# A change to a kernel

A Trainium2 kernel in Tile. Each change is traced through the code before it is run; then its result is given, and at the end why.

## The inputs

From the reference program:

~~~python
D_MODEL = 2048
BATCH = 1
SEQ = 256
DEPTH = 2
N_A_LAYERS = (DEPTH + 1) // 2
N_B_LAYERS = DEPTH - N_A_LAYERS
RET_HEADS = 8
RET_DK = D_MODEL // RET_HEADS
RET_DV = 2 * RET_DK
RET_VDIM = RET_HEADS * RET_DV
RET_CHUNK = 128
ROPE_BASE = 10000.0
GN_EPS = 1e-5
ATT_HEADS = 16
ATT_DH = D_MODEL // ATT_HEADS
MOBA_BLOCK = 256
MOBA_TOPK = 3
MOBA_QCHUNK = 16
REL_BUCKETS = 32
REL_MAX_DIST = 1024
D_FF = 4 * D_MODEL
PLE_DIM = 256
RMS_EPS = 1e-6
NEG_INF = -1e30
kernel_name = "yoco_retention_moba_hybrid"
_drawn_inputs = setup_inputs
def setup_inputs(seed: int = 0) -> dict:
    key = jax.random.key(seed)
    ks = jax.random.split(key, 20)
    f32 = jnp.float32
    def normal(k, shape, fan_in):
        return jax.random.normal(k, shape, f32) * (fan_in ** -0.5)
    def gain(k, shape):
        return 1.0 + 0.02 * jax.random.normal(k, shape, f32)
    ret_cols = 2 * D_MODEL + 2 * RET_VDIM
    return {
        "x": jax.random.normal(ks[0], (BATCH, SEQ, D_MODEL), f32),
        "p": jax.random.normal(ks[1], (DEPTH, BATCH, SEQ, PLE_DIM), f32),
        "ret_norm_g": gain(ks[2], (N_A_LAYERS, D_MODEL)),
        "ret_w_in": normal(ks[3], (N_A_LAYERS, D_MODEL, ret_cols), D_MODEL),
        "ret_w_out": normal(ks[4], (N_A_LAYERS, RET_VDIM, D_MODEL), RET_VDIM),
        "kv_norm_g": gain(ks[5], (D_MODEL,)),
        "w_kv": normal(ks[6], (D_MODEL, 2 * D_MODEL), D_MODEL),
        "att_norm_g": gain(ks[7], (N_B_LAYERS, D_MODEL)),
        "att_w_q": normal(ks[8], (N_B_LAYERS, D_MODEL, D_MODEL), D_MODEL),
        "att_w_o": normal(ks[9], (N_B_LAYERS, D_MODEL, D_MODEL), D_MODEL),
        "rel_bias": 0.5 * jax.random.normal(ks[10], (REL_BUCKETS, ATT_HEADS), f32),
        "mlp_norm_g": gain(ks[11], (DEPTH, D_MODEL)),
        "mlp_w_up": normal(ks[12], (DEPTH, D_MODEL, D_FF), D_MODEL),
        "mlp_w_down": normal(ks[13], (DEPTH, D_FF, D_MODEL), D_FF),
        "ple_norm_g": gain(ks[14], (DEPTH, D_MODEL)),
        "ple_w_up": normal(ks[15], (DEPTH, PLE_DIM, D_MODEL), PLE_DIM),
        "ple_w_gate": normal(ks[16], (DEPTH, D_MODEL, D_MODEL), D_MODEL),
        "final_norm_g": gain(ks[17], (D_MODEL,)),
    }
def setup_inputs(seed=0):
    import zlib
    import numpy as np
    out = dict(_drawn_inputs(seed))
    spreads = {}
    factors = {'kv_norm_g': 8.0,
     'att_norm_g': 8.0,
     'mlp_norm_g': 2.77,
     'ple_norm_g': 42.32,
     'final_norm_g': 8.08}
    for name, (base, spread) in spreads.items():
        noise = np.random.default_rng([zlib.crc32(name.encode()), seed]).standard_normal(out[name].shape)
        drawn = base * np.exp(spread * noise) if base else spread * noise
        out[name] = __import__('jax').numpy.asarray(drawn.astype(out[name].dtype))
    for name, factor in factors.items():
        out[name] = (out[name] * factor).astype(out[name].dtype)
    return out
~~~

## The kernel

This version passes the check below. Parts that the changes do not touch are left out, as marked.

~~~python
import math
from itertools import zip_longest
import numpy as np
import concourse.bacc as bacc
import concourse.bass as bass
import concourse.tile as tile
from concourse import mybir
from concourse.bass_utils import run_bass_kernel_spmd
F32 = mybir.dt.float32
F32R = mybir.dt.float32r
I32 = mybir.dt.int32
AF = mybir.ActivationFunctionType
ALU = mybir.AluOpType
AX = mybir.AxisListType
P = 128
S = 256
D = 2048
KD = D // P
DEPTH = 2
RH, RDK, RDV = 8, 256, 512
RV = RH * RDV
AH, DH = 16, 128
GH = 4
FF = 4 * D
FH = FF // 2
PD = 256
RMS_EPS = 1e-6
GN_EPS = 1e-5
NEG = -1e30
UC = 1024
LEAD = 4
LOOK = 4
SOON = 3
HOLD = 4
WARM = 9
FILL = 5
BR = 32
UPLEAD = 6
FAST = (3, 5, 7, 9, 11, 13)
MLP_ORDER = range(16)
RET_FAST = range(10, 16)
RET_ORDER = (0, 1, 2, 10, 3, 11, 4, 12, 5, 13, 6, 14, 7, 15, 8, 9)
RAWS = 3
RING = 3
G_RET, G_MLP0, G_PLE0, G_KV, G_ATT, G_MLP1, G_PLE1, G_FIN = range(8)
def order_a(tiles, per, lead):
    out = [(n, u) for u in range(per) for n in range(lead)]
    return out + [(n, u) for n in range(lead, tiles) for u in range(per)]
def pack(units):
    u = units.reshape(-1, 2, P, UC).transpose(0, 2, 1, 3)
    return u
def cut_a(w, lead):
    k, n = w.shape
    per, tiles = k // UC, n // P
    u = w.reshape(per, 8, P, tiles, P).transpose(3, 0, 2, 1, 4)
    u = u.reshape(tiles, per, P, UC)
    return np.stack([u[a, b] for a, b in order_a(tiles, per, lead)])
def cut_b(w):
    k, n = w.shape
    u = w.reshape(k // 256, 2, P, n // 512, 512).transpose(3, 0, 2, 1, 4)
    return u.reshape(-1, P, UC)
def cut_s(w):
    u = w.reshape(-1, 2, P, 2, 512).transpose(0, 1, 3, 2, 4).reshape(-1, 4, P, 512)[:, [0, 3, 2, 1]]
    return u.reshape(-1, 2, 2, P, 512).transpose(0, 1, 3, 2, 4).reshape(-1, P, UC)
def cut_d(w):
    u = w.reshape(4, 4, P, 2, 2, P).transpose(0, 3, 2, 4, 1, 5)
    return u.reshape(-1, P, UC)
class Core:
    def __init__(self, nc, tc, pools, io):
        self.nc, self.tc, self.io = nc, tc, io
        self.cp, self.wp, self.sp, self.pp = pools
        self.units, self.slots, self.tasks = [], [], {}
        self.pairs, self.prep, self.loaded, self.spent = [], [], 0, 0
    def begin(self, src, pair):
        s = {"first": len(self.units), "pair": len(self.pairs)}
        self.pairs.append({"src": src, "pair": pair})
        self.slots.append(s)
        return s
    def unit(self, src, j, mm):
        i = len(self.units)
        if j % 2 == 0:
            self.begin(src, j // 2)
        s = self.slots[-1]
        if i > 1:
            self.prep.append((i - (SOON if i < 12 + SOON else LOOK), lambda: self.narrow(s, j % 2)))
        self.units.append(lambda: mm(s["h"][:, j % 2], s["l"][:, j % 2]))
        return i
    def at(self, i, fn):
        self.tasks.setdefault(i, []).append(fn)
    def load(self, p):
        t = p["raw"] = self.wp.tile([P, 2, UC], F32, name="raw", tag="raw", bufs=RAWS)
        self.nc.sync.dma_start(t, self.io[p["src"]][p["pair"]])
    def loads(self):
        while self.loaded < min(len(self.pairs), self.spent + RAWS):
            self.load(self.pairs[self.loaded])
            self.loaded += 1
    def operand(self, s):
        for n in "hl":
            s[n] = self.wp.tile([P, 2, UC], F32R, name=f"w{n}", tag=f"w{n}", bufs=RING)
    def narrow(self, s, u):
        raw = self.pairs[s["pair"]]["raw"]
        if u == 0:
            self.operand(s)
        self.split(s["h"][:, u], s["l"][:, u], raw[:, u])
        self.spent += u
    def wide(self, s, src, n):
        self.operand(s)
        h, l = (s[x].rearrange("p a b -> p (a b)")[:, :n] for x in "hl")
        self.split(h, l, src.rearrange("p a b -> p (a b)")[:, :n])
    def run(self):
        for fn in self.tasks.pop(-1, []):
            fn()
        self.prep.reverse()
        for i, mm in enumerate(self.units):
            self.loads()
            while self.prep and self.prep[-1][0] <= i:
                self.prep.pop()[1]()
                self.loads()
            mm()
            for fn in self.tasks.pop(i, []):
                fn()
        while self.tasks:
            for fn in self.tasks.pop(min(self.tasks)):
                fn()
    def steps(self, i, gen, each=1):
        if not next(gen, True):
            self.at(i + 1, lambda: self.more(i + 1, gen, each))
    def more(self, i, gen, each):
        for _ in range(each):
            if next(gen, True):
                return
        self.at(i + 1, lambda: self.more(i + 1, gen, each))
    def bank(self, name, tag="mm", bufs=4):
        return self.pp.tile([P, 512], F32, name=name, tag=tag, bufs=bufs)
    def aux(self, name):
        return self.bank(name, "aux", 2)
    def slot(self, name, shape=(P, 512), dt=F32):
        return self.sp.tile(list(shape), dt, name=name, tag="s")
    def small(self, name):
        return self.slot(name, (P, S))
    def mm_a(self, ps, wh, wl, rhs, first, last, turned=False):
        mm = self.nc.tensor.matmul
        cut = [slice(k * P, (k + 1) * P) for k in range(8)]
        for low in (True, False) if turned else (False, True):
            for k, c in enumerate(cut):
                end = last and k == 7 and low != turned
                if low:
                    mm(ps[:, S:], wl[:, c], rhs[k][:, :S], start=False, stop=end)
                else:
                    mm(ps, wh[:, c], rhs[k], start=first and k == 0, stop=end)
    def phase_a(self, name, src, base, tiles, per, lead, rhs, evac):
        banks = {}
        for j, (n, u) in enumerate(order_a(tiles, per, lead)):
            def mm(wh, wl, n=n, u=u):
                if u == 0:
                    banks[n] = self.bank(f"{name}{n}", *(("y", 2) if 4 <= n < lead else ()))
                self.mm_a(banks[n], wh, wl, [rhs(u * 8 + k) for k in range(8)], u == 0, u == per - 1, u % 2 == 1)
            i = self.unit(src, base + j, mm)
            if u == per - 1:
                self.at(i, lambda n=n, i=i: self.steps(i, evac(n, banks.pop(n))))
    def phase_d(self, name, src, rhs, evac):
        banks = {}
        for u in range(4):
            for v in range(2):
                def mm(wh, wl, u=u, v=v):
                    m = self.nc.tensor.matmul
                    for n in (2 * v, 2 * v + 1):
                        if u == 0:
                            banks[n] = self.bank(f"{name}{n}")
                        ps = banks[n]
                        for j in range(4):
                            c, x = slice((4 * (n % 2) + j) * P, (4 * (n % 2) + j + 1) * P), rhs(4 * u + j)
                            m(ps, wh[:, c], x, start=u + j == 0, stop=False)
                            m(ps[:, S:], wl[:, c], x[:, :S], start=False, stop=u == 3 and j == 3)
                            if u + v + n == 0 and j == 1:
                                self.idle(FILL)
                i = self.unit(src, 2 * u + v, mm)
                if u == 3:
                    for n in (2 * v, 2 * v + 1):
                        self.at(i, lambda n=n, i=i: self.steps(i, evac(n, banks.pop(n))))
    def mm_b(self, ps, wh, wl, x, t, j, first, last):
        mm = self.nc.tensor.matmul
        c, a, b = slice(j * 512, (j + 1) * 512), slice(t * P, (t + 1) * P), slice(S + t * P, S + (t + 1) * P)
        mm(ps, x[:, a], wh[:, c], start=first, stop=False)
        mm(ps, x[:, a], wl[:, c], start=False, stop=False)
        mm(ps, x[:, b], wh[:, c], start=False, stop=last)
    def phase_b(self, name, src, base, per, rhs, evac):
        banks = []
        for u in range(per):
            def mm(wh, wl, u=u):
                if u == 0:
                    banks.extend(self.bank(f"{name}{t}_") for t in range(2))
                for j in range(2):
                    for t in range(2):
                        self.mm_b(banks[t], wh, wl, rhs(2 * u + j), t, j, u + j == 0, u == per - 1 and j == 1)
            i = self.unit(src, base + u, mm)
        self.at(i, lambda: evac(banks))
        return i
    def project(self, name, src, base, per, rhs, evac):
        for c in range(KD // 4):
            b = len(self.units)
            self.phase_b(f"{name}{c}_", src, base + c * per, per, rhs, lambda banks, c=c, i=b + per - 1: evac(c, banks, i))
    def split(self, dst_h, dst_l, src):
        self.nc.scalar.copy(dst_h, src)
        self.nc.vector.tensor_sub(dst_l, src, dst_h.bitcast(F32))
    def fold(self, dst, ps):
        self.nc.scalar.copy(dst, ps[:, :S])
        self.nc.vector.tensor_add(dst, dst, ps[:, S:])
    def scaled(self, n, g, src):
        t = self.slot(f"x{g}_{n}", dt=F32R)
        gs = self.g[:, g, n:n + 1]
        self.nc.scalar.activation(t[:, :S], src, AF.Copy, scale=gs)
        self.nc.vector.scalar_tensor_tensor(t[:, S:], src, gs, t[:, :S].bitcast(F32), op0=ALU.mult, op1=ALU.subtract)
        return t
    def scaled2(self, n, g, src):
        out = []
        for b in range(2):
            t = self.slot(f"x{g}_{n + b}", dt=F32R)
            out.append((t, src[:, b * S:(b + 1) * S], self.g[:, g, n + b:n + b + 1]))
        for t, x, gs in out:
            self.nc.scalar.activation(t[:, :S], x, AF.Copy, scale=gs)
        for t, x, gs in out:
            self.nc.vector.scalar_tensor_tensor(t[:, S:], x, gs, t[:, :S].bitcast(F32), op0=ALU.mult, op1=ALU.subtract)
        return [t for t, _, _ in out]
    def square(self, c):
        if c == 0:
            self.ssq = self.cp.tile([P, 2, KD // 4], F32, name="ssq", tag="ssq", bufs=2)
        for t in range(2):
            self.nc.scalar.activation(self.slot("sq"), self.h[c][:, t], AF.Square, accum_out=self.ssq[:, t, c:c + 1])
    def turn(self, c, a):
        ps = self.aux("xt")
        for b in range(2):
            for t in range(2):
                o, f = 2 * b + t, 2 * a + b
                self.nc.tensor.transpose(ps[:, o * P:(o + 1) * P], self.h[c][:, t, f * P:(f + 1) * P], self.ident)
        return ps
    def drip(self, c, when, gain):
        self.square(c)
        for a, i in enumerate(when):
            def first(a=a, i=i):
                ps = self.turn(c, a)
                def second():
                    n = 4 * c + 2 * a
                    self.xx[n], self.xx[n + 1] = self.scaled2(n, gain, ps)
                self.at(i + 1, second)
            self.at(i, first)
    def finish(self, c, i, gains):
        self.square(c)
        st = {}
        def turn():
            for a in range(2):
                st[a] = self.turn(c, a)
        def split(f, g, xs):
            n, b = 4 * c + f, f % 2
            xs[n] = self.scaled(n, g, st[f // 2][:, b * S:(b + 1) * S])
# ... lines 256 to 260 left out
    def rsqrt(self, dst, src, eps, n, scale=1.0):
        v = self.nc.vector
        a = self.cp.tile([P, n], F32, name="rs_a", tag="rs_a", bufs=2)
        y = self.cp.tile([P, n], F32, name="rs_y", tag="rs_y", bufs=2)
        w = self.cp.tile([P, n], F32, name="rs_w", tag="rs_w", bufs=2)
        v.tensor_scalar(a, src, scale, eps, op0=ALU.mult, op1=ALU.add)
        v.tensor_single_scalar(y.bitcast(I32), a.bitcast(I32), 1, ALU.logical_shift_right)
        v.tensor_scalar(y.bitcast(I32), y.bitcast(I32), -1, 0x5F3759DF, op0=ALU.mult, op1=ALU.add)
        for c in (3.0, 12.0, 768.0):
            v.tensor_mul(w, y, y)
            v.tensor_mul(w, w, a)
            v.scalar_tensor_tensor(y, w, c, y, op0=ALU.subtract, op1=ALU.mult)
        if dst is None:
            return y
        v.tensor_scalar_mul(dst, y, -1.0 / 8192.0)
    def stats_a(self):
        m = self.cp.tile([P, 2], F32, name="ms", tag="ms", bufs=2)
        self.nc.vector.reduce_sum(m, self.ssq, axis=AX.X)
        self.nc.vector.tensor_scalar_mul(m, m, 1.0 / D)
        self.rn = self.cp.tile([P, 2], F32, name="rn", tag="rn", bufs=2)
        self.rsqrt(self.rn, m, RMS_EPS, 2)
    def spread(self, r):
        ps = self.aux("rb")
        for t in range(2):
            self.nc.tensor.matmul(ps[:, t * P:(t + 1) * P], r[:, t:t + 1].to_broadcast([P, P]), self.ident, start=True, stop=True)
        rb = self.cp.tile([P, S], F32, name="rb", tag="rb", bufs=1)
        self.nc.scalar.copy(rb, ps[:, :S])
        return rb
    def stats_b(self):
        self.rb = self.spread(self.rn)
    def start(self):
        nc, cp, io = self.nc, self.cp, self.io
        self.g = cp.tile([P, 8, KD], F32, name="g")
        nc.scalar.dma_start(self.g, io["gains"])
        warm = cp.tile([P, 2], F32, name="warm")
        nc.vector.memset(warm, 0.0)
        nc.scalar.activation(warm, warm, AF.Silu)
        self.warm(WARM)
        self.h = [cp.tile([P, 2, 512], F32, name=f"h{c}") for c in range(KD // 4)]
        self.xt = [self.slot("xt", (P, 2, S)) for _ in range(KD // 2)]
        raw = self.wp.tile([P, 2, UC], F32, name="raw0", tag="raw", bufs=RAWS)
        first = io["ret_in"][0]
        dma = nc.sync.dma_start
        def load_x(q):
            dma(self.xt[q], io["xt"][:, 2 * q:2 * q + 2])
# ... lines 306 to 313 left out
        raw2 = self.pairs[1]["raw"] = self.wp.tile([P, 2, UC], F32, name="raw2", tag="raw", bufs=RAWS)
# ... lines 315 to 322 left out
        self.ident = cp.tile([P, P], F32, name="ident")
# ... lines 324 to 326 left out
        self.xx = {}
# ... lines 328 to 343 left out
    def warm(self, n):
        self.zero = self.slot("zero", dt=F32R)
        self.nc.vector.memset(self.zero.bitcast(F32), 0.0)
        self.idle(n)
    def idle(self, n):
        ps = self.bank("warm", "y", 2)
        for _ in range(n):
            self.nc.tensor.matmul(ps, self.zero[:, :P], self.zero, start=True, stop=True)
    def start_x(self, n):
        self.xx[n] = self.scaled(n, G_RET, self.xt[n // 2][:, n % 2])
    def load_h(self, c):
        self.nc.sync.dma_start(self.h[c], self.io["xn"][:, :, c * 512:(c + 1) * 512])
    def rot_tables(self):
        r = self.rb[:, None, :].to_broadcast([P, 2, S])
        self.nc.vector.tensor_mul(self.cs, self.cs, r)
    def rotate(self, raw, name):
        v = self.nc.vector
        t1, t2 = self.slot(name + "c", (P, 2, S)), self.slot(name + "s", (P, 2, S))
# ... lines 362 to 373 left out
    def retention(self):
        nc = self.nc
        mm = nc.tensor.matmul
        x, ot = {}, {}
        first = len(self.units)
# ... lines 379 to 386 left out
        for hd in range(RH):
            b, st = len(self.units), {}
            def dec(st=st, hd=hd):
                st["dec"] = self.slot("dec", (P, 384))
                nc.sync.dma_start(st["dec"], self.io["decay"][hd])
            self.at(b, dec)
            def evac_qk(n, ps, st=st, hd=hd):
                nm = "qk"[n // 2]
                if n % 2 == 0:
                    st[nm + "r"] = self.slot(nm + "r", (P, 2, S))
                self.fold(st[nm + "r"][:, n % 2], ps)
                yield
                if n % 2:
                    for _ in range(0 if hd else 8):
                        yield
                    st[nm] = self.rotate(st.pop(nm + "r"), nm)
# ... lines 403 to 425 left out
            def evac_v(banks, st=st):
                st["v"] = self.natural(banks, self.rn)
            self.phase_b(f"v{hd}_", "ret_in", hd * 24 + 8, KD // 2, lambda k: self.xx[k], evac_v)
            def values(st=st):
# ... lines 430 to 439 left out
                mv = self.cp.tile([P, 2, 2], F32, name="mv", tag="mv", bufs=2)
                for t in range(2):
                    bs = self.cp.tile([P, 6], F32, name="bs", tag="bs", bufs=2)
                    nc.vector.bn_stats(bs, ys[t])
                    nc.vector.bn_aggr(mv[:, t], bs)
                r = self.cp.tile([P, 2], F32, name="gr", tag="gr", bufs=2)
# ... lines 446 to 452 left out
            def evac_g(banks, st=st):
                for t in range(2):
                    gs = self.slot("gs")
                    nc.scalar.activation(gs, banks[t], AF.Silu, scale=self.rn[:, t:t + 1])
                    nc.vector.tensor_mul(gs, gs, st["y"][t])
                    st["y"][t] = gs
            self.phase_b(f"g{hd}_", "ret_in", hd * 24 + 16, KD // 2, lambda k: self.xx[k], evac_g)
            def turn(q, c, st=st):
                ps = self.aux("tr")
                for a in range(2):
                    for t in range(2):
                        nc.tensor.transpose(ps[:, (2 * a + t) * P:(2 * a + t + 1) * P], st["y"][t][:, (c + a) * P:(c + a + 1) * P], self.ident)
                yield
                if q in RET_FAST:
                    z = self.slot("z")
                    nc.scalar.copy(z, ps)
                    ps = z
                    yield
                parts = [self.block(x, ot, 2 * q, ps[:, :S], q in RET_FAST), self.block(x, ot, 2 * q + 1, ps[:, S:], False)]
                if q in RET_FAST:
                    parts.append(self.combine(x, q, ps))
                yield from self.both(parts)
            for c in range(2):
                self.at(b + 25 + c, lambda c=c, q=2 * hd + c, i=b + 25 + c, turn=turn: self.steps(i, turn(q, 2 * c)))
        for g in range(2):
            self.sweep(f"ret_out{g}_", "ret_out", g * RV // 256, RET_ORDER, RET_FAST, x, g, ((1, 2), (3, 4)) if g else ((3, 4), (5, 6)), G_MLP0)
    def add(self, gains):
        def evac(c, banks, i):
            for t in range(2):
                self.nc.vector.tensor_add(self.h[c][:, t], self.h[c][:, t], banks[t])
            self.finish(c, i, gains)
        return evac
    def natural(self, banks, r):
        hi, lo = [], []
        for t in range(2):
            a, b = self.slot("vh", dt=F32R), self.slot("vl", dt=F32R)
            sc = r[:, t:t + 1]
            self.nc.scalar.activation(a, banks[t], AF.Copy, scale=sc)
            self.nc.vector.scalar_tensor_tensor(b, banks[t], sc, a.bitcast(F32), op0=ALU.mult, op1=ALU.subtract)
            hi.append(a)
            lo.append(b)
        return hi, lo
    def both(self, gens):
        for _ in zip_longest(*gens):
            yield
    def block(self, x, st, k, src, half):
        if half:
            if st.get("c") is None:
                st["c"] = self.slot("ac", (P, 4, P), F32R)
                h, l = st["c"][:, 0], st["c"][:, 1]
            else:
                h, l = st["c"][:, 2], st["c"][:, 3]
                st["c"] = None
            src = src[:, :P]
            x[k, 0] = h, l
        else:
            z = self.slot("a", dt=F32R)
            h, l = z[:, :S], z[:, S:]
            for t in range(2):
                x[k, t] = z[:, t * P:(t + 1) * P], z[:, S + t * P:S + (t + 1) * P]
        self.nc.scalar.copy(h, src)
        yield
        self.nc.vector.tensor_sub(l, src, h.bitcast(F32))
        yield
    def combine(self, x, q, src):
        v = self.nc.vector
        z = src.rearrange("p (b c) -> p b c", b=4)
        f = self.slot("sf", (P, 4, P))
        v.tensor_sub(f[:, 0:2], z[:, 0::3], z[:, 1:2].to_broadcast([P, 2, P]))
        v.tensor_add(f[:, 2], f[:, 1], z[:, 0])
        v.tensor_sub(f[:, 3], z[:, 2], f[:, 2])
        yield
        h, l = self.slot("sh", dt=F32R), self.slot("sl", dt=F32R)
        f = f.rearrange("p a b -> p (a b)")
        self.nc.scalar.copy(h, f)
        yield
        self.nc.vector.tensor_sub(l, f, h.bitcast(F32))
        for n, name in enumerate(("S3", "S1", "S2", "S4")):
            x[q, name] = h[:, n * P:(n + 1) * P], l[:, n * P:(n + 1) * P]
        yield
    def sweep(self, name, src, first, order, fast, x, g, when, gain, rows=None):
        banks, left = {}, {}
        tags = {"P1": "y", "P5": "y", "Q6": "aux", "Q7": "aux"}
        def add(s, ops):
            for bank, _, _ in ops:
                left[bank] = left.get(bank, 0) + 1
            def mm():
                h, l = (s[n].rearrange("p a (b c) -> p (a b) c", b=2) for n in "hl")
                m = self.nc.tensor.matmul
                for bank, which, j in ops:
                    start = bank not in banks
                    if start:
                        banks[bank] = self.bank(f"{name}{bank}_", *((tags[bank], 2) if bank in tags else ()))
                    left[bank] -= 1
                    ps, (xh, xl) = banks[bank], x[which]
                    m(ps, xh, h[:, j], start=start, stop=False)
                    m(ps, xh, l[:, j], start=False, stop=False)
                    m(ps, xl, h[:, j], start=False, stop=left[bank] == 0)
            self.units.append(mm)
            return len(self.units) - 1
        for n, q in enumerate(order):
            a, b, due = 2 * q, 2 * q + 1, self.slots[-1 if n else -2]["first"]
            s = self.begin(src, first + q)
            if q in fast:
                add(s, [("C01", (q, "S4"), 1), ("C00", (b, 0), 2), ("P1", (a, 0), 0)])
                t = {"first": len(self.units), "pair": s["pair"]}
                self.slots.append(t)
                e = add(t, [("P5", (q, "S1"), 0), ("Q6", (q, "S2"), 1), ("C10", (b, 1), 2), ("Q7", (q, "S3"), 3)])
                self.prep.append((due, lambda s=s, t=t: self.sums(s, t)))
                self.prep.append((due, lambda s=s: self.corner(s)))
                self.prep.append((s["first"], lambda t=t: self.wide(t, t["t"], 2 * UC)))
            else:
                for r in range(2):
                    i = add(s, [(f"C{r}{c}", (k, r), j) for c, ks in ((0, ((a, 0), (b, 2))), (1, ((a, 3), (b, 1)))) for k, j in ks])
                self.prep.append((due, lambda s=s: self.whole(s)))
        last = when is not None and g == 1
        self.at(i - 1, lambda: self.collect(banks, g, 0, rows))
        self.at(i, lambda: self.collect(banks, g, 1, rows))
        for fn, u in zip(self.shared(banks, g, rows), (e + 1, e + 2) + ((i, i) if last else (i + 1, i + 2))):
            self.at(u, fn)
        if when is not None:
            def end():
                for c in range(2):
                    self.drip(2 * g + c, [i + k for k in when[c]], gain)
            self.at(i if last else i + 2, end)
    def accumulate(self, h, src, t, rows, sign=1):
        v = self.nc.vector
        if rows:
            c = t if sign > 0 else 2 + t
            v.scalar_tensor_tensor(h, src, rows["r2"][:, c:c + 1], h, op0=ALU.mult, op1=ALU.add)
        else:
            (v.tensor_add if sign > 0 else v.tensor_sub)(h, h, src)
    def collect(self, banks, g, t, rows):
        for c in range(2):
            self.accumulate(self.h[2 * g + c][:, t], banks[f"C{t}{c}"], t, rows)
    def shared(self, banks, g, rows):
        v = self.nc.vector
        z = {}
        def into(t, c, src, sign=1):
            self.accumulate(self.h[2 * g + c][:, t], src, t, rows, sign)
        def one():
            z["q"], z["u"] = self.slot("q"), self.slot("u")
            self.nc.scalar.copy(z["q"], banks["P1"])
            into(0, 0, z["q"])
        def two():
            v.tensor_sub(z["q"], z["q"], banks["Q6"])
            v.tensor_add(z["u"], z["q"], banks["P5"])
            into(0, 1, z["u"], -1)
        def three():
            v.tensor_add(z["q"], z["q"], banks["Q7"])
            into(1, 0, z["q"])
        def four():
            v.tensor_add(z["q"], z["q"], banks["P5"])
            into(1, 1, z["q"], -1)
        return [one, two, three, four]
    def whole(self, s):
        self.wide(s, self.pairs[s["pair"]]["raw"], 2 * UC)
        self.spent += 1
    def corner(self, s):
        self.wide(s, self.pairs[s["pair"]]["raw"], 3 * UC // 2)
        self.spent += 1
    def sums(self, s, t):
        v = self.nc.vector
        t["t"] = self.wp.tile([P, 2, UC], F32, name="tsum", tag="tsum")
        r, o = (z.rearrange("p a (b c) -> p (a b) c", b=2) for z in (self.pairs[s["pair"]]["raw"], t["t"]))
        v.tensor_add(o[:, 0::3], r[:, 0:2], r[:, 3:4].to_broadcast([P, 2, 512]))
        v.tensor_add(o[:, 1], o[:, 0], r[:, 1])
        v.tensor_add(o[:, 2], o[:, 1], r[:, 2])
    def mlp(self, layer, gains):
        nc = self.nc
        v = nc.vector
        st = {}
        b = len(self.units)
        def rows():
            st["r2"] = self.cp.tile([P, 4], F32, name="r2", tag="r2", bufs=2)
            v.tensor_mul(st["r2"][:, :2], self.rn, self.rn)
            v.tensor_scalar_mul(st["r2"][:, 2:], st["r2"][:, :2], -1.0)
        self.at(b + 4, self.stats_a)
        self.at(b + 6, rows)
        x, pair = {}, {}
        for half in range(2):
            def evac_up(n, ps, half=half):
                q = n // 2
                if n % 2 == 0:
                    pair[q] = self.slot("t", (P, 2, S))
                t = pair[q][:, n % 2]
                self.fold(t, ps)
                yield
                v.scalar_tensor_tensor(t, t, 0.0, t, op0=ALU.max, op1=ALU.mult)
                parts = []
                if n % 2:
                    z = pair.pop(q)
                    if q in FAST:
                        parts.append(self.combine(x, q, z.rearrange("p a b -> p (a b)")))
                        next(parts[0])
                yield
                yield from self.both([self.block(x, st, n, t, q in FAST and n % 2 == 0)] + parts)
            self.phase_a(f"up{half}_", f"mlp_up{layer}", half * 64, 32, 2, 1 if half else UPLEAD, lambda k: self.xx[k], evac_up)
            for g in range(2):
                when = (((2, 3), (5, 7)) if g else ((3, 4), (5, 6))) if half else None
                self.sweep(f"dn{half}{g}_", f"mlp_dn{layer}", (half * 2 + g) * FH // 256, MLP_ORDER, FAST, x, g, when, gains[0], st)
    def ple(self, layer, gains):
        nc = self.nc
        b = len(self.units)
        st = {"up": {}}
        def hold():
            self.xx = {}
        self.at(b + 2, lambda: st.update(x=self.xx))
        self.at(b + 11, hold)
        def load_p():
            st["p"] = self.slot("p", (P, 2, S))
            nc.sync.dma_start(st["p"], self.io["pt"][layer])
        def split_p():
            st["ph"], st["pl"] = self.slot("ph", (P, 2, S), F32R), self.slot("pl", (P, 2, S), F32R)
            self.split(st["ph"], st["pl"], st.pop("p"))
        self.at(b - 10, load_p)
        self.at(b - 6, split_p)
        for c in range(4):
            def mm(wh, wl, c=c):
                for t in range(2):
                    ps = self.bank(f"pu{c}_{t}")
                    for j in range(2):
                        x = st["ph"][:, j, t * P:(t + 1) * P], st["pl"][:, j, t * P:(t + 1) * P]
                        w = wh[:, j * 512:(j + 1) * 512], wl[:, j * 512:(j + 1) * 512]
                        for n, (a, b) in enumerate(((0, 0), (0, 1), (1, 0))):
                            nc.tensor.matmul(ps, x[a], w[b], start=j + n == 0, stop=j == 1 and n == 2)
                    st["up"][c, t] = self.slot(f"pu{c}_{t}")
                    nc.scalar.copy(st["up"][c, t], ps)
            self.unit(f"ple_up{layer}", c, mm)
        self.at(b + 4, self.stats_a)
        def evac(c, banks, i):
            rn = self.rn
            def gate(t):
                s = self.slot("gt")
                nc.scalar.activation(s, banks[t], AF.Sigmoid, scale=rn[:, t:t + 1])
                nc.vector.tensor_mul(s, s, st["up"][c, t])
                nc.vector.tensor_add(self.h[c][:, t], self.h[c][:, t], s)
            def rest():
                gate(1)
                self.finish(c, i + 1, gains)
            gate(0)
            self.at(i + 1, rest)
        if gains != [G_FIN]:
            self.project(f"gt{layer}_", f"ple_gate{layer}", 0, KD // 2, lambda k: st["x"][k], evac)
            return
        self.last(st, f"ple_gate{layer}")
    def last(self, st, src):
        nc = self.nc
        per, hold = KD // 2, HOLD
        b = len(self.units)
        fin = {"ssq": {}}
        def gains():
            for c in range(4):
                fin["g", c] = self.slot(f"gf{c}")
                row = self.io["gfin"]
                nc.sync.dma_start(fin["g", c], bass.AP(tensor=row.tensor, offset=row.offset + c * 512, ap=[[0, P], [1, 512]]))
        self.at(b, gains)
        def flip():
            for c in range(4):
                nc.vector.tensor_scalar_mul(fin["g", c], fin["g", c], -1.0 / 8192.0)
        self.at(b + 4, flip)
        def gate(c, t, bank, cuts=1):
# ... lines 715 to 717 left out
            if c == 0:
                fin["ssq"][t] = self.cp.tile([P, 4 + t], F32, name=f"fssq{t}")
# ... lines 720 to 724 left out
                nc.vector.tensor_mul(s[:, p], s[:, p], st["up"][c, t][:, p])
                nc.vector.tensor_add(h[:, p], h[:, p], s[:, p])
                nc.scalar.activation(self.slot("sq")[:, p], h[:, p], AF.Square, accum_out=fin["ssq"][t][:, c + i:c + i + 1])
            if cuts == 1:
                nc.vector.tensor_mul(h, h, fin["g", c])
        def evac(c, banks, i):
            if c == 0:
                fin["rn"] = self.rn
            for t in range(2):
                gate(c, t, banks[t])
        for c in range(3):
            self.phase_b(f"gl{c}_", src, c * per, per, lambda k: st["x"][k], lambda banks, c=c: evac(c, banks, 0))
        banks, held = [], []
        def mm(wh, wl, u):
            if u == 0:
                banks.extend(self.bank(f"gl3_{t}_") for t in range(2))
            held.append((u, wh, wl))
            if per - hold <= u < per - 1:
                return
            for t in range(2):
                for v, h, l in held:
                    for j in range(2):
                        self.mm_b(banks[t], h, l, st["x"][2 * v + j], t, j, v + j == 0, v == per - 1 and j == 1)
                if u == per - 1:
                    if t:
                        gate(3, 1, banks[1], 2)
                        for c in (0, 2, 3):
                            scale(0, c)
                        norm(1)
                        for c in (0, 1, 3, 2):
                            scale(1, c)
                    else:
                        gate(3, 0, banks[0])
                        norm(0)
            held.clear()
        def norm(t):
            m = self.cp.tile([P, 1], F32, name=f"fm{t}")
            nc.vector.reduce_sum(m, fin["ssq"][t], axis=AX.X)
            fin["r", t] = self.rsqrt(None, m, RMS_EPS, 1, 1.0 / D)
        def scale(t, c):
            r = fin["r", t]
            h = self.h[c][:, t]
            if (t, c) == (1, 3):
                nc.vector.scalar_tensor_tensor(h, h, r, fin["g", c], op0=ALU.mult, op1=ALU.mult)
            elif c == 0:
                nc.vector.tensor_scalar_mul(h, h, r)
            else:
                nc.scalar.activation(h, h, AF.Copy, scale=r)
            q = nc.scalar if (t, c) == (1, 2) else nc.sync
            q.dma_start(self.io["out"][t * P:(t + 1) * P, c * 512:(c + 1) * 512], h)
        for u in range(per):
            self.unit(src, 3 * per + u, lambda wh, wl, u=u: mm(wh, wl, u))
    def bias_rows(self, i):
        nc, cp, io = self.nc, self.cp, self.io
        st = {}
        def load():
            st["rb"] = cp.tile([33, AH], F32, name="relb")
            nc.vector.memset(st["rb"][32:33], NEG)
            nc.sync.dma_start(st["rb"][:32], io["rel_bias"])
            st["oh"] = self.slot("oh", (33, 384))
            nc.sync.dma_start(st["oh"], io["onehot"])
        def rows():
            ps = self.aux("bv")
            nc.tensor.matmul(ps[:AH, :384], st["rb"], st["oh"], start=True, stop=True)
            st["bv"] = self.slot("bv", (AH, 384))
            nc.vector.tensor_copy(st["bv"], ps[:AH, :384])
        def store():
            nc.scalar.dma_start(io["bvec"], st["bv"][:, None, :].to_broadcast([AH, BR, 384]))
# ... lines 793 to 795 left out
    def attention(self):
        nc = self.nc
        mm = nc.tensor.matmul
        first = len(self.units)
# ... lines 800 to 802 left out
        def q_scale():
            sc["s"] = self.cp.tile([P, 2], F32, name="qs")
            nc.vector.tensor_scalar_mul(sc["s"], self.rn, DH ** -0.5)
        self.at(first + 8, q_scale)
        self.ot = {}
        for g in range(AH // GH):
            b, st = len(self.units), {}
            def table(st=st, g=g):
                st["T"] = []
                bv = self.io["bvec"]
                for j in range(0, GH, 2):
                    t = self.slot("T", (P, 2, S))
                    for q in range(0, P, BR):
                        src = bass.AP(tensor=bv.tensor, offset=bv.offset + (g * GH + j) * BR * 384 + 127 - q, ap=[[383, BR], [BR * 384, 2], [1, S]])
                        nc.sync.dma_start(t[q:q + BR], src)
                    st["T"] += [t[:, 0], t[:, 1]]
            self.at(b, table)
            def evac_k(n, ps, st=st):
                t = self.small("kt")
                self.fold(t, ps)
                yield
                yield
                nc.vector.tensor_mul(t, t, self.rb)
                x = self.slot("kx", dt=F32R)
                self.split(x[:, :S], x[:, S:], t)
                st["k", n] = x
            def evac_q(n, ps, st=st):
                t = self.small("qt")
                self.fold(t, ps)
                yield
                x = self.slot("qx", dt=F32R)
                self.split(x[:, :S], x[:, S:], t)
                st["q", n] = x
            self.phase_a(f"ak{g}_", "att", g * 24, GH, 2, LEAD if g == 0 else 1, lambda k: self.xx[k], evac_k)
            self.phase_a(f"aq{g}_", "att", g * 24 + 8, GH, 2, 1, lambda k: self.x2[k], evac_q)
            def logits(j, st=st):
# ... lines 839 to 848 left out
                mx = self.cp.tile([P, 2], F32, name="mx", tag="mx", bufs=2)
                sm = self.cp.tile([P, 2], F32, name="sm", tag="sm", bufs=2)
# ... lines 851 to 861 left out
            def turn(j, st=st):
                p = st.pop(("p", j))
                ps = self.aux("pt")
                for i, (c, o) in enumerate(((0, 0), (1, 1), (2, 2))):
                    nc.tensor.transpose(ps[:, o * P:(o + 1) * P], p[:, c * P:(c + 1) * P], self.ident)
                st["t", j] = []
                for c in (slice(0, S), slice(S, 384)):
                    n = c.stop - c.start
                    x = self.slot("px", (P, 2 * n), F32R)
                    self.split(x[:, :n], x[:, n:], ps[:, c])
                    st["t", j].append(x)
            def evac_v(banks, st=st):
                st["v"] = self.natural(banks, self.rn)
# ... lines 875 to 894 left out
def program(nc, io):
    with tile.TileContext(nc) as tc, tc.manual_schedule(), \
            tc.tile_pool(name="const", bufs=1) as cp, tc.tile_pool(name="w", bufs=1) as wp, \
            tc.tile_pool(name="slots", bufs=61) as sp, \
            tc.tile_pool(name="psum", bufs=1, space=bass.MemoryType.PSUM) as pp, \
            tc.tile_pool(name="dram", bufs=1, space=bass.MemoryType.DRAM) as dp:
        io["bvec"] = dp.tile([AH, BR, 384], F32, name="bvec")
        c = Core(nc, tc, (cp, wp, sp, pp), io)
        c.at(-1, c.start)
        c.retention()
        c.x2 = {}
        c.bias_rows(len(c.units) + 10)
        c.mlp(0, [G_PLE0])
        c.ple(0, [G_KV, G_ATT])
        c.attention()
        c.mlp(1, [G_PLE1])
        c.ple(1, [G_FIN])
        c.run()
def shape_constants():
    f = np.float32
    half = RDK // 2
# ... lines 916 to 929 left out
def kernel(x, p, ret_norm_g, ret_w_in, ret_w_out, kv_norm_g, w_kv, att_norm_g, att_w_q, att_w_o,
# ... lines 931 to 933 left out
    gains = np.stack([arr(g) for g in (ret_norm_g[0], mlp_norm_g[0], ple_norm_g[0], kv_norm_g, att_norm_g[0],
                                       mlp_norm_g[1], ple_norm_g[1], final_norm_g)])
    w_in, w_kv, w_q = arr(ret_w_in)[0], arr(w_kv), arr(att_w_q)[0]
    parts = []
    for h in range(RH):
        q, k = h * RDK, D + h * RDK
        v, g = 2 * D + h * RDV, 2 * D + RV + h * RDV
        qk = np.concatenate([w_in[:, q:q + RDK], w_in[:, k:k + RDK]], 1)
        parts += [cut_a(qk, 1) if h else cut_d(qk), cut_b(w_in[:, v:v + RDV]), cut_b(w_in[:, g:g + RDV])]
    data = {"ret_in": pack(np.concatenate(parts))}
    parts = []
    for g in range(AH // GH):
        c = slice(g * GH * DH, (g + 1) * GH * DH)
        parts += [cut_a(w_kv[:, :D][:, c], LEAD if g == 0 else 1), cut_a(w_q[:, c], 1), cut_b(w_kv[:, D:][:, c])]
    data["att"] = pack(np.concatenate(parts))
    out = arr(ret_w_out)[0]
    data["ret_out"] = pack(np.concatenate([cut_s(out[:, :1024]), cut_s(out[:, 1024:])]))
    data["att_o"] = pack(cut_b(arr(att_w_o)[0]))
    for i in range(DEPTH):
        up, dn = arr(mlp_w_up)[i], arr(mlp_w_down)[i]
        data[f"mlp_up{i}"] = pack(np.concatenate([cut_a(up[:, :FH], UPLEAD), cut_a(up[:, FH:], 1)]))
        parts = [cut_s(dn[:FH, :1024]), cut_s(dn[:FH, 1024:]), cut_s(dn[FH:, :1024]), cut_s(dn[FH:, 1024:])]
        data[f"mlp_dn{i}"] = pack(np.concatenate(parts))
        data[f"ple_up{i}"] = pack(cut_b(arr(ple_w_up)[i]))
        data[f"ple_gate{i}"] = pack(cut_b(arr(ple_w_gate)[i]))
    data["xt"] = x[0].T.reshape(KD, P, S).transpose(1, 0, 2)
    data["xn"] = x[0].reshape(2, P, D).transpose(1, 0, 2)
    data["gfin"] = arr(final_norm_g)[None]
    data["pt"] = p[:, 0].transpose(0, 2, 1).reshape(DEPTH, 2, P, S).transpose(0, 2, 1, 3)
    data["gains"] = gains.reshape(8, KD, P).transpose(2, 0, 1)
    data["rel_bias"] = rel_bias
    data.update(shape_constants())
    data = {k: np.ascontiguousarray(a) for k, a in data.items()}
    nc = bacc.Bacc("TRN2", target_bir_lowering=False, num_devices=1, dynamic_dma_scratch_size=1024)
    io = {k: nc.dram_tensor(k, a.shape, F32, kind="ExternalInput").ap() for k, a in data.items()}
    io["out"] = nc.dram_tensor("out", (S, D), F32, kind="ExternalOutput").ap()
# ... lines 970 to 973 left out
~~~

## The check

Each version is built for the chip and then run in the instruction-level simulator with its race detector on. The run must end, and the outputs must be finite and agree with the reference within bounds. A version can fail by a data race, a semaphore race, a deadlock, NaN or inf, wrong values, a read of memory that it has not written, or a refusal by the build. The simulator fills memory that was never written with NaN and refuses most reads of bytes that still belong to an earlier tile. Tile gives a tile its slot at its first write; tiles of one tag take their slots in the order in which the code first writes them, while other ready work may be reordered; a deadlock over slots is found when the kernel is built. The race detector takes semaphore waits and drains, with what follows from them, as order. Queue order serves between TensorE's matmuls and transposes, except in the row-tile case below; on another engine it does not order a compute instruction's write after an earlier compute instruction's read, whatever the distance. It also counts as data races, when nothing orders them, two engines on one PSUM bank and 32-partition quadrant, reads included; two matmuls from different row tiles of one tiling mode into one bank and quadrant; and two Pool instructions in which different Q7 cores both read or both write the same 16 partitions, the cores being counted from each operand's start partition. A wait on an engine's compute instruction covers its earlier compute instructions. Most reads of SBUF or PSUM bytes last written under another tensor's name are refused, padding included.

## Change 1, to the kernel above

~~~diff
--- before.py
+++ after.py
@@ -22,7 +22,6 @@
 AH, DH = 16, 128
 GH = 4
 FF = 4 * D
-FH = FF // 2
 PD = 256
 RMS_EPS = 1e-6
 GN_EPS = 1e-5
@@ -36,8 +35,9 @@
 FILL = 5
 BR = 32
 UPLEAD = 6
-FAST = (3, 5, 7, 9, 11, 13)
-MLP_ORDER = range(16)
+PART = 16
+MIX = (0, 1, 2)
+LAST = (1, 3, 5)
 RET_FAST = range(10, 16)
 RET_ORDER = (0, 1, 2, 10, 3, 11, 4, 12, 5, 13, 6, 14, 7, 15, 8, 9)
 RAWS = 3
@@ -76,13 +76,14 @@
         self.pairs.append({"src": src, "pair": pair})
         self.slots.append(s)
         return s
-    def unit(self, src, j, mm):
+    def unit(self, src, j, mm, ahead=None):
         i = len(self.units)
         if j % 2 == 0:
             self.begin(src, j // 2)
         s = self.slots[-1]
         if i > 1:
-            self.prep.append((i - (SOON if i < 12 + SOON else LOOK), lambda: self.narrow(s, j % 2)))
+            due = self.slots[-1 - ahead]["first"] if ahead else i - (SOON if i < 12 + SOON else LOOK)
+            self.prep.append((due, lambda: self.narrow(s, j % 2)))
         self.units.append(lambda: mm(s["h"][:, j % 2], s["l"][:, j % 2]))
         return i
     def at(self, i, fn):
@@ -103,10 +104,17 @@
             self.operand(s)
         self.split(s["h"][:, u], s["l"][:, u], raw[:, u])
         self.spent += u
+    def high(self, s, src, n):
+        self.operand(s)
+        self.nc.scalar.copy(s["h"].rearrange("p a b -> p (a b)")[:, :n], src.rearrange("p a b -> p (a b)")[:, :n])
+    def low(self, s, src, n):
+        h, l, w = (x.rearrange("p a b -> p (a b)")[:, :n] for x in (s["h"], s["l"], src))
+        self.nc.vector.tensor_sub(l, w, h.bitcast(F32))
     def wide(self, s, src, n):
-        self.operand(s)
-        h, l = (s[x].rearrange("p a b -> p (a b)")[:, :n] for x in "hl")
-        self.split(h, l, src.rearrange("p a b -> p (a b)")[:, :n])
+        self.high(s, src, n)
+        self.low(s, src, n)
+    def raw(self, s):
+        return self.pairs[s["pair"]]["raw"]
     def run(self):
         for fn in self.tasks.pop(-1, []):
             fn()
@@ -148,14 +156,14 @@
                     mm(ps[:, S:], wl[:, c], rhs[k][:, :S], start=False, stop=end)
                 else:
                     mm(ps, wh[:, c], rhs[k], start=first and k == 0, stop=end)
-    def phase_a(self, name, src, base, tiles, per, lead, rhs, evac):
+    def phase_a(self, name, src, base, tiles, per, lead, rhs, evac, ahead=None):
         banks = {}
         for j, (n, u) in enumerate(order_a(tiles, per, lead)):
             def mm(wh, wl, n=n, u=u):
                 if u == 0:
                     banks[n] = self.bank(f"{name}{n}", *(("y", 2) if 4 <= n < lead else ()))
                 self.mm_a(banks[n], wh, wl, [rhs(u * 8 + k) for k in range(8)], u == 0, u == per - 1, u % 2 == 1)
-            i = self.unit(src, base + j, mm)
+            i = self.unit(src, base + j, mm, ahead)
             if u == per - 1:
                 self.at(i, lambda n=n, i=i: self.steps(i, evac(n, banks.pop(n))))
     def phase_d(self, name, src, rhs, evac):
@@ -283,7 +291,7 @@
         ps = self.aux("rb")
         for t in range(2):
             self.nc.tensor.matmul(ps[:, t * P:(t + 1) * P], r[:, t:t + 1].to_broadcast([P, P]), self.ident, start=True, stop=True)
-        rb = self.cp.tile([P, S], F32, name="rb", tag="rb", bufs=1)
+        rb = self.slot("rb", (P, S))
         self.nc.scalar.copy(rb, ps[:, :S])
         return rb
     def stats_b(self):
@@ -475,7 +483,8 @@
             for c in range(2):
                 self.at(b + 25 + c, lambda c=c, q=2 * hd + c, i=b + 25 + c, turn=turn: self.steps(i, turn(q, 2 * c)))
         for g in range(2):
-            self.sweep(f"ret_out{g}_", "ret_out", g * RV // 256, RET_ORDER, RET_FAST, x, g, ((1, 2), (3, 4)) if g else ((3, 4), (5, 6)), G_MLP0)
+            for _ in self.sweep(f"ret_out{g}_", "ret_out", g * RV // 256, 0, RET_ORDER, RET_FAST, x, g, ((1, 2), (3, 4)) if g else ((3, 4), (5, 6)), G_MLP0):
+                pass
     def add(self, gains):
         def evac(c, banks, i):
             for t in range(2):
@@ -530,9 +539,11 @@
         for n, name in enumerate(("S3", "S1", "S2", "S4")):
             x[q, name] = h[:, n * P:(n + 1) * P], l[:, n * P:(n + 1) * P]
         yield
-    def sweep(self, name, src, first, order, fast, x, g, when, gain, rows=None):
+    def sweep(self, name, src, first, base, order, fast, x, g, when, gain, rows=None, mixed=False):
         banks, left = {}, {}
         tags = {"P1": "y", "P5": "y", "Q6": "aux", "Q7": "aux"}
+        if mixed:
+            tags["C11"] = "y"
         def add(s, ops):
             for bank, _, _ in ops:
                 left[bank] = left.get(bank, 0) + 1
@@ -551,24 +562,34 @@
             self.units.append(mm)
             return len(self.units) - 1
         for n, q in enumerate(order):
-            a, b, due = 2 * q, 2 * q + 1, self.slots[-1 if n else -2]["first"]
-            s = self.begin(src, first + q)
+            a, b = 2 * q, 2 * q + 1
+            s = self.begin(src, first + q - base)
+            back = [z["first"] for z in self.slots[-3:-1]]
+            due = back[0] if mixed or n == 0 else back[1]
             if q in fast:
                 add(s, [("C01", (q, "S4"), 1), ("C00", (b, 0), 2), ("P1", (a, 0), 0)])
                 t = {"first": len(self.units), "pair": s["pair"]}
                 self.slots.append(t)
                 e = add(t, [("P5", (q, "S1"), 0), ("Q6", (q, "S2"), 1), ("C10", (b, 1), 2), ("Q7", (q, "S3"), 3)])
-                self.prep.append((due, lambda s=s, t=t: self.sums(s, t)))
-                self.prep.append((due, lambda s=s: self.corner(s)))
-                self.prep.append((s["first"], lambda t=t: self.wide(t, t["t"], 2 * UC)))
+                if mixed:
+                    self.prep.append((due, lambda s=s: self.high(s, self.raw(s), 3 * UC // 2)))
+                    self.prep.append((due, lambda s=s, t=t: self.sums(s, t)))
+                    self.prep.append((back[1], lambda s=s: self.corner(s, False)))
+                    self.prep.append((back[1], lambda t=t: self.wide(t, t["t"], 2 * UC)))
+                else:
+                    self.prep.append((due, lambda s=s, t=t: self.sums(s, t)))
+                    self.prep.append((due, lambda s=s: self.corner(s)))
+                    self.prep.append((s["first"], lambda t=t: self.wide(t, t["t"], 2 * UC)))
             else:
                 for r in range(2):
                     i = add(s, [(f"C{r}{c}", (k, r), j) for c, ks in ((0, ((a, 0), (b, 2))), (1, ((a, 3), (b, 1)))) for k, j in ks])
                 self.prep.append((due, lambda s=s: self.whole(s)))
+            yield
         last = when is not None and g == 1
-        self.at(i - 1, lambda: self.collect(banks, g, 0, rows))
+        self.at(i if mixed else i - 1, lambda: self.collect(banks, g, 0, rows))
         self.at(i, lambda: self.collect(banks, g, 1, rows))
-        for fn, u in zip(self.shared(banks, g, rows), (e + 1, e + 2) + ((i, i) if last else (i + 1, i + 2))):
+        late = (e + 3, e + 4) if mixed else (i, i) if last else (i + 1, i + 2)
+        for fn, u in zip(self.shared(banks, g, rows), (e + 1, e + 2) + late):
             self.at(u, fn)
         if when is not None:
             def end():
@@ -608,8 +629,10 @@
     def whole(self, s):
         self.wide(s, self.pairs[s["pair"]]["raw"], 2 * UC)
         self.spent += 1
-    def corner(self, s):
-        self.wide(s, self.pairs[s["pair"]]["raw"], 3 * UC // 2)
+    def corner(self, s, both=True):
+        if both:
+            self.high(s, self.raw(s), 3 * UC // 2)
+        self.low(s, self.raw(s), 3 * UC // 2)
         self.spent += 1
     def sums(self, s, t):
         v = self.nc.vector
@@ -630,27 +653,39 @@
         self.at(b + 4, self.stats_a)
         self.at(b + 6, rows)
         x, pair = {}, {}
-        for half in range(2):
-            def evac_up(n, ps, half=half):
-                q = n // 2
-                if n % 2 == 0:
-                    pair[q] = self.slot("t", (P, 2, S))
-                t = pair[q][:, n % 2]
-                self.fold(t, ps)
-                yield
-                v.scalar_tensor_tensor(t, t, 0.0, t, op0=ALU.max, op1=ALU.mult)
-                parts = []
-                if n % 2:
-                    z = pair.pop(q)
-                    if q in FAST:
-                        parts.append(self.combine(x, q, z.rearrange("p a b -> p (a b)")))
-                        next(parts[0])
-                yield
-                yield from self.both([self.block(x, st, n, t, q in FAST and n % 2 == 0)] + parts)
-            self.phase_a(f"up{half}_", f"mlp_up{layer}", half * 64, 32, 2, 1 if half else UPLEAD, lambda k: self.xx[k], evac_up)
+        tiles, blocks = FF // P, FF // 256
+        fast = [q for q in range(blocks) if q % (PART // 2) in (MIX if q < blocks - PART // 2 else LAST)]
+        def evac_up(n, ps):
+            q = n // 2
+            if n % 2 == 0:
+                pair[q] = self.slot("t", (P, 2, S))
+            t = pair[q][:, n % 2]
+            self.fold(t, ps)
+            yield
+            nc.scalar.activation(t, t, AF.Relu)
+            nc.scalar.activation(t, t, AF.Square)
+            gens = [self.block(x, st, n, t, q in fast and n % 2 == 0)]
+            if n % 2:
+                z = pair.pop(q)
+                if q in fast:
+                    gens.append(self.combine(x, q, z.rearrange("p a b -> p (a b)")))
+            yield from self.both(gens)
+        up, dn = f"mlp_up{layer}", f"mlp_dn{layer}"
+        def x_up(k):
+            return self.xx[k]
+        self.phase_a("up0_", up, 0, PART, 2, UPLEAD, x_up, evac_up)
+        for part in range(tiles // PART):
+            last = part == tiles // PART - 1
+            b = part * PART // 2
             for g in range(2):
-                when = (((2, 3), (5, 7)) if g else ((3, 4), (5, 6))) if half else None
-                self.sweep(f"dn{half}{g}_", f"mlp_dn{layer}", (half * 2 + g) * FH // 256, MLP_ORDER, FAST, x, g, when, gains[0], st)
+                when = (((2, 3), (5, 7)) if g else ((3, 4), (5, 6))) if last else None
+                sw = self.sweep(f"dn{part}{g}_", dn, (part * 2 + g) * PART // 2, b, range(b, b + PART // 2), fast, x, g, when, gains[0], st, not last)
+                for p in range(PART // 2):
+                    if not last:
+                        n = (part + 1) * PART + g * PART // 2 + p
+                        self.phase_a(f"up{n}_", up, 2 * n, 1, 2, 1, x_up, lambda _, ps, n=n: evac_up(n, ps), 2)
+                    next(sw)
+                next(sw, None)
     def ple(self, layer, gains):
         nc = self.nc
         b = len(self.units)
@@ -951,8 +986,8 @@
     data["att_o"] = pack(cut_b(arr(att_w_o)[0]))
     for i in range(DEPTH):
         up, dn = arr(mlp_w_up)[i], arr(mlp_w_down)[i]
-        data[f"mlp_up{i}"] = pack(np.concatenate([cut_a(up[:, :FH], UPLEAD), cut_a(up[:, FH:], 1)]))
-        parts = [cut_s(dn[:FH, :1024]), cut_s(dn[:FH, 1024:]), cut_s(dn[FH:, :1024]), cut_s(dn[FH:, 1024:])]
+        data[f"mlp_up{i}"] = pack(np.concatenate([cut_a(up[:, :PART * P], UPLEAD), cut_a(up[:, PART * P:], 1)]))
+        parts = [cut_s(dn[k:k + PART * P, c:c + 1024]) for k in range(0, FF, PART * P) for c in (0, 1024)]
         data[f"mlp_dn{i}"] = pack(np.concatenate(parts))
         data[f"ple_up{i}"] = pack(cut_b(arr(ple_w_up)[i]))
         data[f"ple_gate{i}"] = pack(cut_b(arr(ple_w_gate)[i]))
~~~

### Trace

1. Hunks in order.
   - Constants: `FH`, the old `FAST` and `MLP_ORDER` go; `PART = 16`, `MIX = (0, 1, 2)`, `LAST = (1, 3, 5)` come.
   - `unit` and `phase_a`: an `ahead` argument moves the due index of the `wh`/`wl` preparation.
   - `high`, `low`, `raw`: `wide` cut in two (tags `wh`, `wl`).
   - `spread`: `rb` moves from the const pool to tag `s`.
   - `sweep`: becomes a generator, with `base`, `mixed`, a `y` tag for `C11`, new due indices, and later `collect` and `shared` tasks.
   - `corner`: a `both` flag.
   - `mlp`: four parts of 16 up tiles. Up units interleave with down units, and Relu and Square run on ScalarE.
   - `kernel`: `mlp_up` and `mlp_dn` packing.

2. Packing. `FF // P` is 64 tiles and `blocks` is 32. The host puts tiles 0..15 with lead 6 in 32 units, then tiles 16..63 in order. The single-tile call uses base `2 * n`, hence pair `n`; for n = 16 that is pair 16, right after pairs 0..15. Down pairs: `first = (part*2+g)*8` and `first + q - base` give 0..7 for part 0, g 0, and 56..63 for part 3, g 1. The host nests k over columns the same way, so the indices agree.

3. Operand ring (`RING = 3`) in a mixed fast stretch, slot order `up_n, s_n, t_n`. `back[0]` is `t_{n-1}` and `back[1]` is `up_n`. The narrow of `up_n` is due at `s_{n-1}`, which takes the place of the finished `up_{n-1}`. `high(s_n)` is due at `t_{n-1}`, when `s_{n-1}` is done. `wide(t_n)` is due at `up_n`, when `t_{n-1}` is done. `wl` is first written in the same order. Due indices rise, so the `prep[-1][0] <= i` loop takes each in time.

4. `tsum` has one buffer. `sums` for n is due at `t_{n-1}`; the previous `tsum` was read by `wide(t_{n-1})` at `up_{n-1}`, two slots earlier in the code. Raw: `corner(s, False)` raises `spent` only after `low`, the last reader along with `sums`. No stale read results.

5. Can three `y` tiles live in two banks in a mixed sweep? The fast blocks are the first three, so P1 and P5 open first. With last fast unit e, units e+1, e+2 are up units and e+3, e+4 are the first whole block. C11 is first written in unit e+4 (r = 1). P1's only reader, `one`, runs after unit e+1. C11 therefore takes P1's bank. P5's last reader, `four`, runs after e+4, before the next sweep's P1. The `mm` tag holds C00, C01, C10 and one up bank: four. This closes.

6. New ScalarE operations: Relu and Square in place on an SBUF float32 tile written by `fold`. Operands are legal, and max(t,0) squared equals the old value. The read of `t` follows in code and Tile adds the waits.

7. The last part is not mixed, with fast blocks 25, 27, 29. Its g = 0 sweep has `when = ((3, 4), (5, 6))`, and with `last` false, `end` runs after unit i+2, i being that sweep's last unit. `drip` then puts `turn` tasks after units i+3, i+4, i+5 and i+6, each taking an `aux` bank, and the reader `second` one unit later. Does this fit beside the g = 1 sweep's own `aux` tiles Q6 and Q7?
   - g = 1 units: block 24 whole is i+1, i+2; block 25 fast is i+3 (`s`) and i+4 (`t`). Unit i+4 first writes Q6 and Q7.
   - Before the change the first fast block was q = 3: units i+1..i+6 were whole and Q6 opened in i+8, after the last `second` at i+7. The retention order (0, 1, 2, 10) gives the same gap.
   - After the change the first writes under `aux` are: xt(i+3), Q6 and Q7 (unit i+4, run before its tasks), xt(i+4), xt(i+5), xt(i+6). There are two slots.

8. Slots by hand. xt(i+3) takes one, Q6 the other. Q7 waits for `scaled2` on the first xt, which does not itself need Q7, so this alone is a wait that can end. Then xt(i+4) needs Q6's or Q7's bank. Q6 accumulates over blocks 25, 27, 29, ending at e = i+12, and is read by `two` at e+2 = i+14. Q7 is read by `three` at i+1 of this sweep's own end or, since `last` is true here, at its i, later still.

9. Can reordering rescue it, by running the later Q6 matmuls before the transposes of xt(i+4)? Those matmuls do not depend on the xt. But `two` does `tensor_sub(z["q"], z["q"], banks["Q6"])`, and `z["q"]` is a tag `s` tile first written in `one` at e+1 = i+13. The tag `s` tiles written earlier in the code include the `xx` tiles of `scaled2` on xt(i+4), at i+5. First writes within a tag keep code order, so `z["q"]` comes after those `xx` tiles. These need xt(i+4), which needs Q6 or Q7 released, which needs `two` or `three` through `z["q"]`. The cycle closes: xt(i+4) → Q6 release → `two` → `z["q"]` → `xx` → xt(i+4). It does not depend on how the rest is ordered. Without reordering, the transposes stand ahead of Q6's remaining matmuls on TensorE, which is the same block sooner.

10. Other places. `rb` in tag `s` takes one more of 61 slots; the peak cannot be formed, since `attention`, `logits` and `values` are partly left out. The mixed sweeps have `when` None, so no `drip` meets Q6 and Q7 there. In the final g = 1 sweep `end` runs at i after `three`, with no further sweep behind it.

11. Weighing. Data, indices, ring and `y` banks hold. The one fault found is step 7: moving the first fast block of the final sweeps to the second position opens Q6 and Q7 in the middle of the `aux` transposes from g = 0. It is certain on every schedule that keeps the tag order, and a slot cycle is found at the build, before any value is computed. The forecast is a deadlock over the `aux` slots in the first MLP.

Verdict before the run: it deadlocks (chance of passing: 6 in 100).

### Result

The version deadlocked.

~~~text
DeadlockException: Deadlock detected!
Tile xt_11148 (needed by I-11149, InstMatmult from kernel.py::243) is waiting for a slot of tag 'aux' of pool 'psum' (bufs=2); all of that tag's slots are held by dn31_Q6__11137, dn31_Q7__11144.
If the tiles on a line above must be live at the same time, raise bufs= for their tag or give some of them another tag.
  line 1005, in kernel: program(nc, io)
  line 931, in program: with tile.TileContext(nc) as tc, tc.manual_schedule(), \
~~~

## Trying a fix

Steps 7 to 9 found it: `dn31_Q6__11137` and `dn31_Q7__11144` hold both `aux` slots while `xt_11148` (I-11149) waits. `LAST` set it off. A repair must open them after the fourth `xt`; moving the fast positions keeps their number and the packing.

~~~diff
--- before.py
+++ after.py
@@ -38,5 +38,5 @@
 PART = 16
 MIX = (0, 1, 2)
-LAST = (1, 3, 5)
+LAST = (3, 4, 6)
 RET_FAST = range(10, 16)
 RET_ORDER = (0, 1, 2, 10, 3, 11, 4, 12, 5, 13, 6, 14, 7, 15, 8, 9)
~~~

Three whole blocks now precede the first fast one, so Q6 and Q7 open in unit i+8, after the last `xt` reader at i+7. Two fast blocks become adjacent; their operand and `tsum` turns still follow use. Block 6 gives e = i-2, so `two` runs at i, and the last block stays whole. The risk is another slot cycle, likely in tag `s` through `rb` and the interleaved parts, that this deadlock hid; a pass is still more likely. Chance of passing: 76 in 100.

The patched version passed the check.

The pass confirms the patch for the check. The patched version was not run on a chip. It cures the fault: every `xt` is released before Q6 and Q7 open, and three fast blocks remain. It gives up only the spacing, as blocks 27 and 28 are adjacent. "A repair must open them after the fourth `xt`" is too strong: later `drip` times could also separate them. `RET_ORDER` needs no mend. The `rb` move was not tested alone.

## Why change 1 failed

The deciding rule comes from the message: a new tile of a tag waits while all of that tag's slots are held by live tiles. The check supplies the order of first writes within a tag, and the code supplies the cycle that keeps the holders live. Before the change three whole blocks stood ahead of the first fast one, so the delayed `xt` tiles were already read when the long-lived accumulators opened.

On a chip. The build stops while the instructions are being ordered, so no program exists and nothing reaches a chip.

The trace in hindsight. Steps 7 to 9 decided it, and their unit counts and the cycle through `z["q"]` hold. Step 1 says "later `collect` and `shared` tasks". In mixed sweeps `three` and `four` move to e+3 and e+4, while i is e+20, so they run earlier than the old i+1 and i+2; only one `collect` moves later, from i-1 to i. Step 4 puts `wide(t_{n-1})` "at `up_{n-1}`". It is due there, which is the slot two before `t_{n-1}`, so its closure stands. Step 10 left the `rb` growth in tag `s` open, over left-out lines; the patched version keeps that `rb` and passes, which settles it for the check. The same pass supports the closures of steps 2 to 6, though no run tested those hunks alone.

To carry over. When a change moves the block at which a sweep first opens long-lived accumulators, list by unit number every other tile of the same tag that the previous sweep's delayed tasks still open, and check that each of them either is released before the accumulators take the last free slots, or can wait for a slot without holding up the readers that release the accumulators.
